# A change to a kernel

A Trainium2 kernel in raw Bass. Each change is traced through the code before it is run; then its result is given, and at the end why.

## The inputs

From the reference program:

~~~python
D_MODEL = 1024
BATCH = 1
SEQ = 256
DEPTH = 1
DN_HEADS = 8
DN_HEAD_DIM = 128
DN_WIDTH = DN_HEADS * DN_HEAD_DIM
DN_CONV = 4
DN_CHUNK = 64
MOBA_HEADS = 8
MOBA_HEAD_DIM = 128
MOBA_WIDTH = MOBA_HEADS * MOBA_HEAD_DIM
MOBA_BLOCK = 256
MOBA_TOPK = 3
MOBA_QCHUNK = 16
REL_BUCKETS = 32
REL_MAX_DIST = 2048
N_BRANCH = 2
SPLITS = (3 * DN_WIDTH, DN_WIDTH, DN_HEADS, DN_HEADS, 3 * MOBA_WIDTH, MOBA_WIDTH, N_BRANCH * D_MODEL)
D_IN_PROJ = sum(SPLITS)
NORM_EPS = 1e-6
NEG_INF = -1e30
kernel_name = 'hybrid_deltanet_moba_block'
_drawn_inputs = setup_inputs
def setup_inputs(seed: int = 0) -> dict:
    key = jax.random.key(seed)
    ks = jax.random.split(key, 12)
    f32 = jnp.float32
    x = jax.random.normal(ks[0], (BATCH, SEQ, D_MODEL), f32)
    norm_pre_w = 1.0 + 0.1 * jax.random.normal(ks[1], (D_MODEL,), f32)
    w_in = jax.random.normal(ks[2], (D_MODEL, D_IN_PROJ), f32) * D_MODEL ** -0.5
    b_gate = 0.1 * jax.random.normal(ks[3], (N_BRANCH * D_MODEL,), f32)
    conv_w = jax.random.normal(ks[4], (DN_CONV, 3 * DN_WIDTH), f32) * DN_CONV ** -0.5
    dn_a_log = jnp.log(jax.random.uniform(ks[5], (DN_HEADS,), f32, minval=1.0, maxval=16.0))
    dt = jnp.exp(jax.random.uniform(ks[6], (DN_HEADS,), f32, minval=math.log(1e-3), maxval=math.log(1e-1)))
    dn_dt_bias = dt + jnp.log(-jnp.expm1(-dt))
    dn_onorm_w = 1.0 + 0.1 * jax.random.normal(ks[7], (DN_HEAD_DIM,), f32)
    rel_bias = 0.5 * jax.random.normal(ks[8], (REL_BUCKETS, MOBA_HEADS), f32)
    w_branch = jax.random.normal(ks[9], (N_BRANCH, DN_WIDTH, D_MODEL), f32) * DN_WIDTH ** -0.5
    w_out = jax.random.normal(ks[10], (D_MODEL, D_MODEL), f32) * D_MODEL ** -0.5
    norm_post_w = 1.0 + 0.1 * jax.random.normal(ks[11], (D_MODEL,), f32)
    return {'x': x, 'norm_pre_w': norm_pre_w, 'w_in': w_in, 'b_gate': b_gate, 'conv_w': conv_w,
            'dn_a_log': dn_a_log, 'dn_dt_bias': dn_dt_bias, 'dn_onorm_w': dn_onorm_w,
            'rel_bias': rel_bias, 'w_branch': w_branch, 'w_out': w_out, 'norm_post_w': norm_post_w}
def setup_inputs(seed=0):
    import zlib
    import numpy as np
    out = dict(_drawn_inputs(seed))
    spreads = {}
    factors = {}
    for name, (base, spread) in spreads.items():
        noise = np.random.default_rng([zlib.crc32(name.encode()), seed]).standard_normal(out[name].shape)
        drawn = base * np.exp(spread * noise) if base else spread * noise
        out[name] = __import__('jax').numpy.asarray(drawn.astype(out[name].dtype))
    for name, factor in factors.items():
        out[name] = (out[name] * factor).astype(out[name].dtype)
    return out
~~~

## The kernel

This version passes the check below. Parts that the changes do not touch are left out, as marked.

~~~python
from contextlib import ExitStack
import numpy as np
import concourse.bass as bass
from concourse import mybir
F32 = mybir.dt.float32
F32R = mybir.dt.float32r
ALU = mybir.AluOpType
ACT = mybir.ActivationFunctionType
AX_X = mybir.AxisListType.X
P = 128
HALF = P // 2
D = 1024
SEQ = 256
NC = SEQ // P
KT = D // P
HEADS = 8
EPS = 1e-6
NEG_INF = -1e30
BUCKETS, MAX_DIST = 32, 2048
SCALE = float(P) ** -0.5
CONV = 4
BLK = 32
NBLK = P // BLK
SLOTS = 4
LEAD = 2
WARM = 8
FIRST = "KVKKKVKKKKVVVVVV"
K_TILES = [n for n, kind in enumerate(FIRST) if kind == "K"]
V_TILES = [n for n, kind in enumerate(FIRST) if kind == "V"]
EARLY = 12
GATES_A = len(FIRST)
HEAD0 = GATES_A + EARLY
PER_HEAD = 6
GATES_B = HEAD0 + HEADS * PER_HEAD
BRANCH0 = GATES_B + 2 * KT - EARLY
# ... lines 36 to 54 left out
def shape_constants():
# ... lines 56 to 60 left out
    half = BUCKETS // 2
    far = np.maximum(dist, 1).astype(np.float32)
    large = half + (np.log(far / np.float32(half)) / np.float32(np.log(MAX_DIST / half))
                    * np.float32(BUCKETS - half)).astype(np.int32)
    bucket = np.where(dist < half, np.maximum(dist, 0), np.minimum(large, BUCKETS - 1))
# ... lines 66 to 70 left out
def build(nc, x, norm_pre_w, w_in, b_gate, conv_w, dn_a_log, dn_dt_bias, dn_onorm_w, rel_bias, w_branch, w_out,
          norm_post_w, consts, onehot, out):
    with ExitStack() as ctx:
        def sb(name, shape, dt=F32):
            return ctx.enter_context(nc.sbuf_tensor(name, shape, dt))
        def sem(name):
            return ctx.enter_context(nc.semaphore(name))
        banks = ctx.enter_context(nc.psum_tensor("banks", [P, 8 * 512], F32))
        bank = [banks[:, 512 * i:512 * i + 512] for i in range(8)]
        bA, bB, bC, bD, bE, bF = bank[2:]
        raw = sb("raw", [P, SLOTS, D])
        w_hi = sb("w_hi", [P, SLOTS, D], F32R)
        w_lo = sb("w_lo", [P, SLOTS, D], F32R)
# ... lines 84 to 87 left out
        vec = sb("vec", [P, ROWS])
        vec_half = sb("vec_half", [P, ROWS])
        won = sb("won", [P, 1])
        wbd = sb("wbd", [P, KT, 2 * HEADS])
        wbd2 = sb("wbd2", [P, KT, 4 * HEADS], F32R)
# ... lines 93 to 100 stand in the diff
        gt = sb("gt", [P, 12, NC, HEADS])
        tab = sb("tab", [P, 11, HEADS])
        ng = sb("ng", [P, NC, HEADS])
        grow = sb("grow", [HEADS, SEQ])
        ssqk = sb("ssqk", [P, NC, HEADS])
        tk = sb("tk", [P, 2, NC, HEADS])
        power = sb("power", [P, 2, NC, 2])
        acc = sb("acc", [P, 2, SEQ])
        tacc = sb("tacc", [P, 2, SEQ])
        kT_all = sb("kT_all", [P, HEADS, SEQ])
        k0_all = sb("k0_all", [P, HEADS, P])
        act = sb("act", [P, 2, 2, SEQ])
        bT = sb("bT", [P, 2, SEQ])
        tz = sb("tz", [P, 2, SEQ])
        gza = sb("gza", [P, 2, SEQ])
        gzb = sb("gzb", [P, SEQ])
        th_a = sb("th_a", [P, KT, SEQ])
        late = EARLY - KT
        th_E = sb("th_E", [P, late + HEADS, SEQ])
# ... lines 120 to 126 left out
        junk = sb("junk", [P, 512])
        so = sb("so", [P, 8])
        lac = sb("lac", [P, 2, 2, P])
        sc = sb("sc", [P, BIAS_W])
# ... lines 131 to 138 stand in the diff
        def two(start):
            return sub[:, start:start + 256].rearrange("p (c n) -> p c n", c=NC)
        u2, xl, oo, on = [two(0), two(256)], two(512), two(768), two(1024)
        v0, v0d, s1, r1, qs, v1 = (sub[:, 1280 + P * i:1280 + P * i + P] for i in range(6))
        th_b = th_E[:, 0:KT, :]
        E_all = th_E[:, late:late + HEADS, :].rearrange("p h (c n) -> p h c n", c=NC)
        E_flat = th_E[:, late:late + HEADS, :].rearrange("p h n -> p (h n)")
        la_all = xin[:].rearrange("p c n -> p (c n)").rearrange("p (h c n) -> p h c n", h=HEADS, c=NC)
        climbing = xin[:].rearrange("p c n -> p (c n)").rearrange("p (h n) -> p h n", h=HEADS)
# ... lines 148 to 153 stand in the diff
        flat_bias = bias[:].rearrange("p h n -> p (h n)")
        bias_rows = nc.dram_tensor("bias_rows", [HEADS, BIAS_W], F32, kind="Internal").ap()
        g_rows = nc.dram_tensor("g_rows", [HEADS, SEQ], F32, kind="Internal").ap()
        m_blocks = nc.dram_tensor("m_blocks", [HEADS * NC, NBLK, BLK, BLK], F32, kind="Internal").ap()
# ... lines 158 to 164 left out
        def one(a):
            return a.rearrange("p (a n) -> p a n", a=1)
        def chunks(a):
            return a.rearrange("p (c n) -> p c n", c=NC)
        def lo_done(n):
            return 2 if isinstance(n, int) and n == 0 else n + 3
# ... lines 171 to 185 left out
        s_bT = sem("s_bT")
# ... lines 187 to 204 left out
        s_gate_th = sem("s_gate_th")
# ... lines 206 to 211 left out
        s_gz = sem("s_gz")
# ... lines 213 to 215 left out
        s_hi = sem("s_hi")
# ... lines 217 to 225 left out
        s_lo = sem("s_lo")
        s_m2 = sem("s_m2")
        s_m32 = sem("s_m32")
        s_m_hi = sem("s_m_hi")
# ... lines 230 to 264 left out
        s_raw = [sem(f"s_raw{i}") for i in range(SLOTS)]
# ... lines 266 to 283 left out
        s_tile = sem("s_tile")
        s_turned = sem("s_turned")
        s_tz = sem("s_tz")
# ... lines 287 to 301 left out
        s_ya32 = sem("s_ya32")
        s_yb32 = sem("s_yb32")
        s_yhi_a = sem("s_yhi_a")
        s_yhi_b = sem("s_yhi_b")
# ... lines 306 to 311 stand in the diff
            for c in range(NC):
                sp.dma_start(xin[:, c, :], x[0, c * P:(c + 1) * P, :]).then_inc(s_x_in[c], 16)
            sp.dma_start(cst[:, 0:P], consts[:, 0:P]).then_inc(s_ident, 16)
            sp.dma_start(rows[0:R_GATE, :], conv_w.rearrange("k (t p) -> (k t) p", p=P)).then_inc(s_rows, 16)
# ... lines 316 to 318 left out
            def load(n, t, src):
                if t % 2 == 0 and not (isinstance(n, int) and n < SLOTS):
                    sp.wait_ge(s_lo, n)
                slot = t % SLOTS
                sp.dma_start(raw[:, slot, :].rearrange("p (k n) -> p k n", k=src.shape[1]), src).then_inc(s_raw[slot], 16)
# ... lines 324 to 342 left out
            for g in range(EARLY):
                load(GATES_A + g, GATES_A + g, w_tile(COL_GATE + P * g))
            for h in range(HEADS):
                for t in range(PER_HEAD):
                    n = HEAD0 + PER_HEAD * h + t
                    load(n, n, w_tile(HEAD_COLS[t] + P * h))
            for g in range(EARLY, 2 * KT):
                load(GATES_B + g - EARLY, GATES_B + g - EARLY, w_tile(COL_GATE + P * g))
            with sp.Fori(0, KT // 2) as i:
                for t in range(4):
                    load(BRANCH0 + i * 4 + t, t, w_branch[1 - t % 2][:, bass.ds((i * 2 + t // 2) * P, P)]
# ... lines 354 to 356 left out
            for k in range(KT):
# ... lines 358 to 367 left out
        def _(pool):
# ... lines 369 to 410 left out
            def mask_decay(half):
                pool.wait_ge((s_E_in, s_E_in2)[half], 16)
                part = E_all[:, 4 * half:4 * half + 4].rearrange("p h c n -> p (h c) n")
# ... lines 414 to 416 left out
            def store_blocks(half):
                pool.wait_ge(s_la, 8 * half + 8)
                for b in range(NBLK):
                    part = slice(BLK * b, BLK * b + BLK)
# ... lines 421 to 485 left out
            for b in range(NBLK):
                part = slice(BLK * b, BLK * b + BLK)
# ... lines 488 to 531 left out
        def _(sa):
            ac = nc.scalar.activation
# ... lines 534 to 541 left out
            ac(flat_bias[:, D:D + D // 2], xin[:, 1, 0:D // 2], ACT.Square,
               accum_out=tiny[:, 1:2]).then_inc(s_pre_sq[1], 1)
            sa.wait_ge(s_pre_r, 3)
            ac(xn[:, 0, :], xin[:, 0, :], ACT.Copy, scale=tiny[:, 2:3]).then_inc(s_pre_x[0], 1)
            sa.wait_ge(s_vec, 2)
            split_hi(0, 0, 1)
            for k in range(KT):
                sa.wait_ge(s_hT, k + 1)
                ac(h_hi[:, k, :], bank[k][:, 0:SEQ], ACT.Copy, scale=vec[:, R_PRE + k:R_PRE + k + 1]).then_inc(s_h_hi, 1)
            split_hi(1, 1, 1)
            sa.wait_ge(s_bd_w, 16)
            nc.scalar.copy(wbd2[:, :, 0:2 * HEADS], wbd[:]).then_inc(s_bd_hi, 1)
            def gates(S):
                if S == 7:
                    sa.wait_ge(s_bd, 1)
                    ac(gt[:, 0], bd[:, :, 0:HEADS], ACT.Tanh, scale=0.5).then_inc(s_ga, 1)
                    sa.wait_ge(s_gv, 2)
                    ac(gt[:, 2], gt[:, 1], ACT.Abs).then_inc(s_ga, 1)
                    sa.wait_ge(s_ga, 2)
                    ac(gt[:, 3], gt[:, 2], ACT.Exp, scale=-1.0).then_inc(s_ga, 1)
                    sa.wait_ge(s_small, 32)
                    ac(tiny[:, 16:24], alog[:], ACT.Exp).then_inc(s_ga, 1)
                    sa.wait_ge(s_gs, 1)
                    ac(gt[:, 5], gt[:, 4], ACT.Ln).then_inc(s_ga, 1)
                elif S == 13:
                    sa.wait_ge(s_gc, 3)
                    ac(tab[:, 7, :], tab[:, 5, :], ACT.Exp).then_inc(s_tab, 1)
                    ac(tab[:, 8, :], gt[:, 9, 0], ACT.Exp).then_inc(s_tab, 1)
            def decay(i):
                h, c = i // NC, i % NC
                sa.wait_ge(s_Em, h // 4 + 1)
                ac(E_all[:, h, c, :], E_all[:, h, c, :], ACT.Exp, bias=ng[:, c, h:h + 1]).then_inc(s_E, 1)
            def key_front(j, s):
                a = j % 2
                if s == 0:
                    sa.wait_ge(s_tile, K_TILES[j] + 1)
                    if j >= 2:
                        sa.wait_ge(s_kact, j - 1)
                    ac(acc[:, a, :], bank[a][:, 0:SEQ], ACT.Copy, scale=tap(CONV - 1, 1, j)).then_inc(s_tap0, 1)
                elif s == 2:
                    sa.wait_ge(s_tap, 3 * j + 3)
                    ac(tacc[:, a, :], acc[:, a, :], ACT.Tanh, scale=0.5).then_inc(s_tanh, 1)
            def key_tokens(j):
                sa.wait_ge(s_kt_p, j + 1)
                ps = bD[:, 0:256]
                for c in range(NC):
                    if j or c:
                        sa.wait_ge(s_ksq, 2 * j + c)
                    ac(junk[:, 0:P], ps[:, P * c:P * c + P], ACT.Square,
                       accum_out=ssqk[:, c, j:j + 1]).then_inc(s_ksq, 1)
                nc.scalar.copy(k0_all[:, j, :], ps[:, 0:P]).then_inc(s_k0, 1)
            def value_front(i):
                group, c = i // NC, i % NC
# ... lines 595 to 606 stand in the diff
                t, ps = s // 3 - 1, bank[n % 2][:, 0:SEQ]
# ... lines 608 to 630 stand in the diff
                    sa.wait_ge(s_v_p, g + 1)
                    sa.wait_ge(s_vn, HEADS // 2)
                    if g >= 2:
                        sa.wait_ge(s_r1, g - 1)
                    for c in range(NC):
                        ac(vb[:, c, :], bA[:, P * c:P * c + P], ACT.Copy, scale=tab[:, 2 + c, g:g + 1]).then_inc(s_vb, 1)
# ... lines 637 to 639 left out
                    for c in range(NC):
                        if g or c:
                            sa.wait_ge(s_qsq, 2 * g + c)
                        ac(junk[:, P:2 * P], bB[:, P * c:P * c + P], ACT.Square,
                           accum_out=ssq[:, c:c + 1]).then_inc(s_qsq, 1)
                elif s == 17:
                    sa.wait_ge(s_nmx, g + 1)
                    ac(sc[:, 0:256], sc[:, 0:256], ACT.Exp, bias=mx[:, 2:3], accum_out=mx[:, 4:5]).then_inc(s_pexp, 1)
                    ac(sc[:, 256:384], sc[:, 256:384], ACT.Exp, bias=mx[:, 3:4],
                       accum_out=mx[:, 5:6]).then_inc(s_pexp, 1)
                elif s == 19:
                    sa.wait_ge(s_rsum, g + 1)
                    ac(sc[:, 0:256], sc[:, 0:256], ACT.Copy, scale=mx[:, 6:7]).then_inc(s_pn, 1)
                    ac(sc[:, 256:384], sc[:, 256:384], ACT.Copy, scale=mx[:, 7:8]).then_inc(s_pn, 1)
                elif s == 22:
                    sa.wait_ge(s_pt_p, g + 1)
                    nc.scalar.copy(pt[:], bB[:, 0:BIAS_W]).then_inc(s_pt, 1)
                elif s == 26:
                    sa.wait_ge(s_yb32, g + 1)
                    nc.scalar.copy(y_hi[:, 1, g:g + 1, :], one(y32[:, 1, :])).then_inc(s_yhi_b, 1)
            def stage_w(g, s):
                if s == 1:
                    sa.wait_ge(s_v0_p, g + 1)
                    ac(v0d, bE[:, 0:P], ACT.Copy, scale=tab[:, 6, g:g + 1]).then_inc(s_v0, 1)
                    ac(v0, bE[:, 0:P], ACT.Copy, scale=tab[:, 0, g:g + 1]).then_inc(s_v0, 1)
                elif s == 3:
                    sa.wait_ge(s_s1_p, g + 1)
                    nc.scalar.copy(s1, bE[:, 0:P]).then_inc(s_s1, 1)
                elif s == 4:
# ... lines 669 to 671 left out
                    ac(junk[:, 256:384], oo[:, 0, :], ACT.Square, scale=P ** -0.5, accum_out=so[:, 0:1]).then_inc(s_so, 1)
                elif s == 5:
                    sa.wait_ge(s_qs_p, g + 1)
                    ac(qs, bF[:, P:2 * P], ACT.Copy, scale=tab[:, 7, g:g + 1]).then_inc(s_qs, 1)
                elif s == 8:
                    sa.wait_ge(s_v1_p, g + 1)
                    ac(v1, bE[:, 0:P], ACT.Copy, scale=tab[:, 1, g:g + 1]).then_inc(s_v1, 1)
                elif s == 11:
                    sa.wait_ge(s_oo, 2 * g + 2)
                    sa.wait_ge(s_so, 2 * g + 1)
                    ac(junk[:, 256:384], oo[:, 1, :], ACT.Square, scale=P ** -0.5,
                       accum_out=so[:, 1:2]).then_inc(s_so, 1)
                elif s == 13:
                    sa.wait_ge(s_f, 2 * g + 2)
                    for c in range(NC):
                        ac(on[:, c, :], oo[:, c, :], ACT.Copy, scale=so[:, 6 + c:7 + c]).then_inc(s_on, 1)
                elif s == 15:
                    sa.wait_ge(s_ya32, g + 1)
                    nc.scalar.copy(y_hi[:, 0, g:g + 1, :], one(y32[:, 0, :])).then_inc(s_yhi_a, 1)
            for S in range(3 * BRANCH0):
                n, part = S // 3, S % 3
                gates(S)
                for j in range(HEADS):
                    key_front(j, S - 3 * K_TILES[j] - 3)
# ... lines 696 to 704 left out
                for g in range(HEADS):
                    stage_w(g, S - W0 - UW_STRIDE * g)
                    stage_a(g, S - A0 - A_STRIDE * g)
                    if 3 <= S - A0 - A_STRIDE * g < 3 + A_STRIDE:
# ... lines 709 to 723 stand in the diff
                        nc.scalar.copy(m_hi[:, bass.ds(d, 1), :], m32.rearrange("p (a n) -> p a n", a=1)).then_inc(s_m_hi, 1)
            for k in range(KT - LEAD):
                split_hi(OUT0 + k + LEAD, k + LEAD, (OUT0 + k + LEAD) // SLOTS + 1)
            for b in range(2 * NC):
                sa.wait_ge(s_o_p, b + 1)
                ac(squares, bank[2 + b], ACT.Square, scale=D ** -0.5,
# ... lines 730 to 732 left out
        def _(ve):
            v = nc.vector
            def split_lo(n, t):
                ve.wait_ge(s_hi, n + 1)
                if not (isinstance(n, int) and n < SLOTS):
                    ve.wait_ge(s_tile, n - SLOTS + 1)
                cols = slice(0, D)
                v.tensor_tensor(w_lo[:, t % SLOTS, cols], raw[:, t % SLOTS, cols],
                                w_hi[:, t % SLOTS, cols].bitcast(F32), ALU.subtract).then_inc(s_lo, 1)
            v.memset(acc[:, 0, :], 0.0).then_inc(s_zero, 1)
            ve.wait_ge(s_x_in[1], 16)
            v.tensor_tensor_reduce(flat_bias[:, D + D // 2:2 * D], xin[:, 1, D // 2:],
                                   xin[:, 1, D // 2:], 1.0, 0.0, ALU.mult, ALU.add, tiny[:, 4:5]).then_inc(s_pre_sq[1], 1)
            ve.wait_ge(s_vec_p, 1)
            v.tensor_copy(vec[:], bank[7][:, 0:ROWS]).then_inc(s_vec, 1)
            ve.wait_ge(s_vec, 1)
            v.tensor_scalar(vec_half[:], vec[:], 0.5, None, ALU.mult).then_inc(s_vec, 1)
            ve.wait_ge(s_pre_r, 5)
            v.tensor_scalar(xn[:, 1, :], xin[:, 1, :], tiny[:, 3:4], None, ALU.mult).then_inc(s_pre_x[1], 1)
            def first_lo(n, half, signal):
                cols = slice(D // 2 * half, D // 2 * half + D // 2)
                ve.wait_ge(s_hi, n + 1)
                v.tensor_tensor(w_lo[:, n, cols], raw[:, n, cols], w_hi[:, n, cols].bitcast(F32),
                                ALU.subtract).then_inc(signal, 1)
            first_lo(0, 0, s_lo)
            for k in range(KT):
                ve.wait_ge(s_h_hi, k + 1)
                v.scalar_tensor_tensor(out=h_lo[:, k, :], in0=bank[k][:, 0:SEQ], scalar=vec[:, R_PRE + k:R_PRE + k + 1],
                                       in1=h_hi[:, k, :].bitcast(F32), op0=ALU.mult, op1=ALU.subtract).then_inc(s_h_lo, 1)
            ve.wait_ge(s_lo, 2)
            first_lo(1, 0, s_lo)
            first_lo(1, 1, s_lo)
# ... lines 765 to 767 left out
            v.tensor_scalar(won[:], vec[:, R_ON:R_ON + 1], -0.5, None, ALU.mult).then_inc(s_vec, 1)
            def gates(S):
                if S == 5:
                    ve.wait_ge(s_bd_m, 1)
                    v.tensor_copy(bd_T, bA[0:4 * HEADS, 0:SEQ]).then_inc(s_bd_t, 1)
# ... lines 773 to 805 left out
            def key_front(j, s):
# ... lines 807 to 812 left out
                elif s == 3:
                    ve.wait_ge(s_tanh, j + 1)
                    v.scalar_tensor_tensor(out=kT_all[:, j, :], in0=tacc[:, a, :], scalar=1.0, in1=acc[:, a, :],
                                           op0=ALU.add, op1=ALU.mult).then_inc(s_kact, 1)
            def similarity(j):
# ... lines 818 to 823 left out
                for c in range(NC):
                    ps = (bA, bC)[j % 2][:, P * c:P * c + P]
                    v.scalar_tensor_tensor(out=la_all[:, j, c, :], in0=ps, scalar=tab[:, c, j:j + 1],
                                           in1=E_all[:, j, c, :], op0=ALU.mult, op1=ALU.mult).then_inc(s_la, 1)
            def blocks(start, size):
                return sub[:, start:start + 2 * 528].rearrange("p (b x) -> p b x", b=2)[:, :, 0:size]
            def substitution(i):
                if i == 0:
# ... lines 832 to 839 left out
                    v.tensor_tensor(share, pairs[:, :, :, 1, 0:16], above.to_broadcast([P, 2, 7, 16]),
                                    ALU.mult).then_inc(s_mdiag, 1)
                    ve.wait_ge(s_mdiag, 2)
                    v.tensor_tensor(pairs[:, :, :, 0, 0:16], pairs[:, :, :, 0, 0:16], share, ALU.add).then_inc(s_mdiag, 1)
# ... lines 844 to 859 left out
                v.tensor_tensor(term, solved.to_broadcast(shape), rows_m.to_broadcast(shape), ALU.mult).then_inc(s_sub, 1)
                ve.wait_ge(s_sub, 2 * i + 1)
                v.tensor_reduce(t0.rearrange("p m k -> p k m")[:, low:low + count, m:m + cols], term, AX_X,
                                ALU.add).then_inc(s_sub, 1)
            def front(h, s):
                n = HEAD0 + PER_HEAD * h + s // 3 - 1
                t, ps = s // 3 - 1, bank[n % 2]
                if t < 2 and s % 3 < 2:
                    base = 24 + 6 * h + 3 * t
# ... lines 869 to 875 stand in the diff
                        ve.wait_ge(s_qs_p, h - 1)
# ... lines 877 to 885 stand in the diff
                    ve.wait_ge(s_A_p, g + 1)
                    if g >= 2:
                        ve.wait_ge(s_o1_p, g - 1)
                    v.tensor_tensor(at, chunks(bA[:, 0:256]), E_all[:, g], ALU.mult).then_inc(s_A, 1)
                elif s == 15:
# ... lines 891 to 895 left out
                    v.scalar_tensor_tensor(out=sc[:, 0:256], in0=bC[:, 0:256], scalar=SCALE, in1=bias[:, g, :],
                                           op0=ALU.mult, op1=ALU.add).then_inc(s_sc, 1)
                    v.scalar_tensor_tensor(out=sc[:, 256:384], in0=bC[:, 256:384], scalar=SCALE, in1=bias[:, g, P:2 * P],
                                           op0=ALU.mult, op1=ALU.add).then_inc(s_sc, 1)
# ... lines 900 to 904 left out
                    v.tensor_scalar(mx[:, 2:4], mx[:, 0:2], -1.0, None, ALU.mult).then_inc(s_nmx, 1)
# ... lines 906 to 908 left out
                elif s == 25:
                    ve.wait_ge(s_pv_p, g + 1)
                    ve.wait_ge(s_gz, 2 * g + 2)
                    if g:
                        ve.wait_ge(s_ylo_b, g)
                    v.scalar_tensor_tensor(out=y32[:, 1, :], in0=bA[:, 0:SEQ], scalar=0.5, in1=gzb[:],
                                           op0=ALU.mult, op1=ALU.mult).then_inc(s_yb32, 1)
                elif s == 27:
                    ve.wait_ge(s_yhi_b, g + 1)
                    v.tensor_tensor(y_lo[:, 1, g:g + 1, :], one(y32[:, 1, :]),
                                    y_hi[:, 1, g:g + 1, :].bitcast(F32), ALU.subtract).then_inc(s_ylo_b, 1)
# ... lines 920 to 957 left out
            def stage_w(g, s):
# ... lines 959 to 961 left out
                elif s == 5:
                    ve.wait_ge(s_ks_p, g + 1)
                    ve.wait_ge(s_vb, 2 * g + 2)
                    v.scalar_tensor_tensor(out=r1, in0=bE[:, 0:P], scalar=tab[:, 7, g:g + 1], in1=vb2[:, g % 2, 1, :],
                                           op0=ALU.mult, op1=ALU.add).then_inc(s_r1, 1)
                elif s == 10:
                    ve.wait_ge(s_o1_p, g + 1)
                    ve.wait_ge(s_qs, g + 1)
                    v.tensor_tensor(oo[:, 1, :], bF[:, 0:P], qs, ALU.add).then_inc(s_oo, 1)
                elif s == 14:
# ... lines 972 to 974 left out
                    ve.wait_ge(s_gz, 2 * g + 1)
                    v.scalar_tensor_tensor(out=y32[:, 0, :], in0=bF[:, 0:SEQ], scalar=won[:], in1=gza[:, g % 2, :],
                                           op0=ALU.mult, op1=ALU.mult).then_inc(s_ya32, 1)
                elif s == 16:
                    ve.wait_ge(s_yhi_a, g + 1)
                    v.tensor_tensor(y_lo[:, 0, g:g + 1, :], one(y32[:, 0, :]),
                                    y_hi[:, 0, g:g + 1, :].bitcast(F32), ALU.subtract).then_inc(s_ylo_a, 1)
            for S in range(3 * BRANCH0):
                n, part = S // 3, S % 3
                gates(S)
                for j in range(HEADS):
                    key_front(j, S - 3 * K_TILES[j] - 3)
# ... lines 987 to 990 left out
                    stage_u(g, S - U0 - UW_STRIDE * g)
                    stage_a(g, S - A0 - A_STRIDE * g)
                    if 3 <= S - A0 - A_STRIDE * g < 3 + A_STRIDE:
                        front(g, S - A0 - A_STRIDE * g)
# ... lines 995 to 1013 stand in the diff
                        v.tensor_tensor(m32, m2[:, 0, :], m2[:, 1, :], ALU.add).then_inc(s_m32, 1)
                        ve.wait_ge(s_m_hi, d + 2)
                        v.tensor_tensor(m_lo[:, bass.ds(d, 1), :], one(m32), m_hi[:, bass.ds(d, 1), :].bitcast(F32),
                                        ALU.subtract).then_inc(s_m_lo, 1)
            for k in range(KT - LEAD):
                split_lo(OUT0 + k + LEAD, k + LEAD)
            ve.wait_ge(s_post, 16)
            for c in range(NC):
                for e in range(2):
                    cols = slice(512 * e, 512 * e + 512)
                    ve.wait_ge(s_o_sq, 2 * c + e + 1)
                    v.tensor_tensor(res[:, c, cols], bank[2 + 2 * c + e], post[:, cols], ALU.mult).then_inc(s_o_w, 1)
                ve.wait_ge(s_o_w, 2 * c + 2)
                ve.wait_ge(s_o_r, c + 1)
                ve.wait_ge(s_raw[c], 16 * (TILES // SLOTS + 1))
                for e in range(2):
                    cols = slice(512 * e, 512 * e + 512)
                    v.scalar_tensor_tensor(out=res[:, c, cols], in0=res[:, c, cols], scalar=tiny[:, 30 + c:31 + c],
                                           in1=raw[:, c, cols], op0=ALU.mult, op1=ALU.add).then_inc(s_o_f, 1)
        @block.tensor
        def _(pe):
            mm = nc.tensor.matmul
            tp = nc.tensor.transpose
            pe.wait_ge(s_zero, 1)
            for n in range(WARM):
                if n == WARM - 3:
                    pe.wait_ge(s_rows, 64)
                    pe.wait_ge(s_ident, 16)
                    tp(bank[7][:, 0:ROWS], rows[0:ROWS, :], ident[0:ROWS, 0:ROWS]).then_inc(s_vec_p, 1)
                mm(bank[6][:, 0:SEQ], acc[:, 0, 0:P], acc[:, 0, :], start=True, stop=True)
            for c in range(NC):
                pe.wait_ge(s_pre_x[c], 1)
            for k in range(KT):
                if k == 7:
                    pe.wait_ge(s_vec, 1)
                for c in range(NC):
                    last = tp(bank[k][:, P * c:P * c + P], xn[:, c, P * k:P * k + P], ident)
                last.then_inc(s_hT, 1)
            def gates(S):
                if S == 4:
                    pe.wait_ge(s_bd_s, 1)
                    pe.wait_ge(s_h_lo, KT)
                    for k in range(KT):
                        for h_part in (h_hi, h_lo):
                            last = mm(bA[0:4 * HEADS, 0:SEQ], wbd2[:, k, :], h_part[:, k, :],
                                      start=k == 0 and h_part is h_hi, stop=k == KT - 1 and h_part is h_lo)
                    last.then_inc(s_bd_m, 1)
                elif S == 6:
                    pe.wait_ge(s_bd_t, 1)
                    for c in range(NC):
                        last = tp(bA[:, 256 + 4 * HEADS * c:256 + 4 * HEADS * (c + 1)], bd_T[:, P * c:P * c + P],
                                  ident[0:4 * HEADS, 0:4 * HEADS])
                    last.then_inc(s_bd_p, 1)
                    pe.wait_ge(s_hot, 32)
                    pe.wait_ge(s_relb, 1)
                    mm(bB[0:HEADS, 0:BIAS_W], relb[:], hot, start=True, stop=True).then_inc(s_bias_p, 1)
                elif S == 12:
# ... lines 1071 to 1073 left out
                    for c in range(NC):
                        mm(bB[0:HEADS, P * c:P * c + P], tab[:, 9 + c, :], tri, start=True, stop=True)
                    mm(bA[:, 0:16], tri, tab[:, 9:11, :], start=True, stop=True)
                    mm(bA[:, 16:32], ones, tab[:, 9:11, :], start=True, stop=True).then_inc(s_gc_p, 1)
            def third(n, t, part, right_hi, right_lo, first_tile=False, out_bank=None):
                ps = bank[t % 2 if out_bank is None else out_bank][:, 0:SEQ]
                slot = t % SLOTS
                if part == 0:
                    pe.wait_ge(s_hi, n + 1)
                    pe.wait_ge(s_lo, lo_done(n) if not isinstance(n, int) or n != 1 else 3)
                elif isinstance(n, int) and n == 1:
                    pe.wait_ge(s_lo, 4)
                for i in range(8 * part, 8 * part + 8):
                    k, which = i // 3, i % 3
                    if first_tile and which == 0:
                        pe.wait_ge(s_h_lo, max(k, 1) + 1)
                    w = (w_lo if which == 2 else w_hi)[:, slot, P * k:P * k + P]
                    r = (right_lo if which == 1 else right_hi)[:, k, :]
# ... lines 1092 to 1097 stand in the diff
                if part == 0:
                    pe.wait_ge(s_hi, n + 1)
                    pe.wait_ge(s_lo, lo_done(n))
                for m in range(4 * part, 4 * part + 4):
                    kk, c, which = m // 6, m // 3 % 2, m % 3
                    if group == 1 and q == 0 and m == 3:
                        pe.wait_ge(s_vtok, 1)
                    left = (h_lo if which == 2 else h_hi)[:, 2 * q + kk, P * c:P * c + P]
                    right = (w_lo if which == 1 else w_hi)[:, slot, 512 * kk:512 * kk + 512]
                    last = mm(((bE, bF), (bB, bE))[group][c], left, right, start=q == 0 and kk == 0 and which == 0,
                              stop=q == 3 and kk == 1 and which == 2)
                    if q == 3 and kk == 1 and which == 2 and c == 0:
                        last.then_inc(s_vg_p, 1)
                if part == 2:
                    last.then_inc(s_tile, 1)
                    if q == 3:
                        pe.wait_ge(s_tile, n + 1)
                        pe.sem_inc(s_vg_p, 1)
            def bank_free(n):
                if n < GATES_A:
                    j = K_TILES.index(n)
                    if j >= 2:
                        pe.wait_ge(s_tap, 3 * (j - 1))
                elif n < HEAD0:
                    g = n - GATES_A
                    if g < 2:
                        pe.wait_ge(s_tap, 3 * (HEADS - 1 + g))
                    else:
                        pe.wait_ge(s_gate_th, g - 1)
                elif n < GATES_B:
                    h, t = (n - HEAD0) // PER_HEAD, (n - HEAD0) % PER_HEAD
                    if t < 2:
# ... lines 1130 to 1136 stand in the diff
                        pe.wait_ge(s_bT, 2 * h + t - 3)
# ... lines 1138 to 1146 stand in the diff
                    pe.wait_ge(s_k0, j)
                else:
                    pe.wait_ge(s_h_lo, KT)
                for c in range(NC):
                    last = tp(bD[:, P * c:P * c + P], kT_all[:, j, P * c:P * c + P], ident)
                last.then_inc(s_kt_p, 1)
            def similarity(j):
# ... lines 1154 to 1157 left out
                for c in range(NC):
                    k = kT_all[:, j, P * c:P * c + P]
                    last = mm((bA, bC)[j % 2][:, P * c:P * c + P], k, k, start=True, stop=True)
                last.then_inc(s_G_p, 1)
            def stage_a(g, s):
                p = g % 2
                q_T, v_T = act[:, p, 0, :], act[:, p, 1, :]
                if s == 11:
                    pe.wait_ge(s_act, g + 1)
                    if g:
                        pe.wait_ge(s_yb32, g)
# ... lines 1169 to 1172 left out
                    for c in range(NC):
                        last = tp(bA[:, P * c:P * c + P], v_T[:, P * c:P * c + P], ident)
                    last.then_inc(s_v_p, 1)
                    for c in range(NC):
                        last = tp(bB[:, P * c:P * c + P], q_T[:, P * c:P * c + P], ident)
                    last.then_inc(s_q_p, 1)
                elif s == 13:
                    pe.wait_ge(s_vb, 2 * g + 2)
                    for c in range(NC):
                        last = mm(bA[:, P * c:P * c + P], kT_all[:, g, P * c:P * c + P],
                                  q_T[:, P * c:P * c + P], start=True, stop=True)
                    last.then_inc(s_A_p, 1)
                elif s == 14:
                    pe.wait_ge(s_bT, 2 * g + 2)
                    if g:
                        pe.wait_ge(s_sc, 2 * g)
                    mm(bC[:, 0:256], bT[:, 1, P:2 * P], bT[:, 0, :], start=True, stop=True)
                    mm(bC[:, 256:384], bT[:, 1, 0:P], bT[:, 0, 0:P], start=True, stop=True).then_inc(s_sc_p, 1)
# ... lines 1191 to 1196 left out
                elif s == 24:
                    pe.wait_ge(s_pt, g + 1)
                    pe.wait_ge(s_A, g + 1)
                    mm(bA[:, 0:256], vtok_all[:, 0, P * g:P * g + P], pt[:, 0:256], start=True, stop=False,
                       skip_group_check=True)
                    mm(bA[:, P:2 * P], vtok_all[:, 1, P * g:P * g + P], pt[:, 256:384], start=False, stop=True,
                       skip_group_check=True).then_inc(s_pv_p, 1)
            def stage_u(g, s):
# ... lines 1205 to 1218 left out
                elif s == 6:
                    pe.wait_ge(s_u12, 2 * g + 2)
                    mm(bD[:, 2 * P:3 * P], lac[:, g % 2, 1, :], T[:, :, 0:HALF], start=True, stop=True).then_inc(s_x_p, 1)
                elif s == 9:
                    pe.wait_ge(s_x, 5 * g + 5)
                    pe.wait_ge(s_u, 6 * g + 4)
                    mm(bD[:, 3 * P:4 * P], xl[:, 1, :], U[:, :, HALF:], start=True, stop=True).then_inc(s_d_p, 1)
            def stage_w(g, s):
                U, at, vb, p = u2[g % 2], at2[:, g % 2], vb2[:, g % 2], g % 2
                if s == 0:
# ... lines 1229 to 1232 left out
                    mm(bE[:, 0:P], U[:, 0, :], vb[:, 0, :], start=True, stop=True).then_inc(s_v0_p, 1)
                elif s == 2:
                    pe.wait_ge(s_v0, 2 * g + 2)
                    mm(bE[:, 0:P], k0_all[:, g, :], v0d, start=True, stop=True).then_inc(s_s1_p, 1)
                    pe.wait_ge(s_A, g + 1)
                    if g:
                        pe.wait_ge(s_ya32, g)
                    mm(bF[:, 0:P], at[:, 0, :], v0, start=True, stop=True).then_inc(s_o0_p, 1)
                elif s == 4:
                    pe.wait_ge(s_s1, g + 1)
                    mm(bE[:, 0:P], kT_all[:, g, P:2 * P], s1, start=True, stop=True).then_inc(s_ks_p, 1)
                    pe.wait_ge(s_oo, 2 * g + 1)
                    mm(bF[:, P:2 * P], act[:, p, 0, P:2 * P], s1, start=True, stop=True).then_inc(s_qs_p, 1)
                elif s == 7:
                    pe.wait_ge(s_r1, g + 1)
                    mm(bE[:, 0:P], U[:, 1, :], r1, start=True, stop=True).then_inc(s_v1_p, 1)
                elif s == 9:
                    pe.wait_ge(s_v1, g + 1)
                    pe.wait_ge(s_qs, g + 1)
                    mm(bF[:, 0:P], at[:, 1, :], v1, start=True, stop=True).then_inc(s_o1_p, 1)
                elif s == 14:
                    pe.wait_ge(s_on, 2 * g + 2)
                    pe.wait_ge(s_oo, 2 * g + 2)
                    for c in range(NC):
                        last = tp(bF[:, P * c:P * c + P], on[:, c, :], ident)
                    last.then_inc(s_ot_p, 1)
            for S in range(3 * BRANCH0):
                n, part = S // 3, S % 3
# ... lines 1261 to 1267 left out
                    stage_u(g, S - U0 - UW_STRIDE * g)
                    stage_a(g, S - A0 - A_STRIDE * g)
                if n < GATES_A and FIRST[n] == "V":
                    value_third(n, part)
# ... lines 1272 to 1288 stand in the diff
                              w[:, (OUT0 + k) % SLOTS, 512 * e:512 * e + 512],
                              start=k == 0 and m is m_hi and w is w_hi, stop=k == KT - 1 and m is m_lo)
                return last
            for k in range(KT - SLOTS):
                pe.wait_ge(s_hi, OUT0 + k + 1)
                pe.wait_ge(s_lo, lo_done(OUT0 + k))
                pe.wait_ge(s_m_lo, k + 1)
                for c in range(NC):
                    for e in range(2):
                        last = out_products(k, c, e)
                last.then_inc(s_tile, 1)
            for c in range(NC):
                for halves in ((range(2),) if c == 0 else ((0,), (1,))):
                    for k in range(KT - SLOTS, KT):
                        if c == 0:
                            pe.wait_ge(s_hi, OUT0 + k + 1)
                            pe.wait_ge(s_lo, lo_done(OUT0 + k))
                            pe.wait_ge(s_m_lo, k + 1)
                        for e in halves:
                            last = out_products(k, c, e)
                            if k == KT - 1:
                                last.then_inc(s_o_p, 1)
_INS = ['x', 'norm_pre_w', 'w_in', 'b_gate', 'conv_w', 'dn_a_log', 'dn_dt_bias', 'dn_onorm_w', 'rel_bias',
        'w_branch', 'w_out', 'norm_post_w']
def kernel(**inputs):
# ... lines 1314 to 1321 left out
    args.append(nc.dram_tensor("out_0_dram", (1, SEQ, D), F32, kind="ExternalOutput").ap())
# ... lines 1323 to 1325 left out
~~~

## The check

Each version is built for the chip and then run in the instruction-level simulator with its race detector on. The run must end, and the outputs must be finite and agree with the reference within bounds. A version can fail by a data race, a semaphore race, a deadlock, NaN or inf, wrong values, a read of memory that it has not written, or a refusal by the build. The simulator fills memory that was never written with NaN and refuses most reads of bytes that still belong to an earlier tile.

## Change 1, to the kernel above

~~~diff
--- before.py
+++ after.py
@@ -93,8 +93,7 @@
         bd_lo = sb("bd_lo", [P, NC, 2 * HEADS])
         alog = sb("alog", [P, HEADS])
         dtb = sb("dtb", [P, HEADS])
-        h_hi = sb("h_hi", [P, KT, SEQ], F32R)
-        h_lo = sb("h_lo", [P, KT, SEQ], F32R)
+        h_parts = sb("h_parts", [P, KT, 2, SEQ], F32R)
         bias = sb("bias", [P, HEADS, SEQ])
         tiny = sb("tiny", [P, 32])
         bd = sb("bd", [P, NC, 2 * HEADS])
@@ -131,8 +130,7 @@
         mx = sb("mx", [P, 8])
         pt = sb("pt", [P, BIAS_W])
         y32 = sb("y32", [P, 2, SEQ])
-        y_hi = sb("y_hi", [P, 2, HEADS, SEQ], F32R)
-        y_lo = sb("y_lo", [P, 2, HEADS, SEQ], F32R)
+        y_parts = sb("y_parts", [P, 2, HEADS, 2, SEQ], F32R)
         m0 = sub[:, 0:D]
         t0 = sub[:, D:D + 512].rearrange("p (m k) -> p m k", k=BLK)
         products = sub[:, D + 512:2 * D + 512]
@@ -148,6 +146,8 @@
         m2, m32 = acc, tacc[:, 0, :]
         squares = T_all[:].rearrange("p h c n -> p (h c n)")[:, 0:512]
         post = vtok_all[:, 0, :]
+        h_hi, h_lo = h_parts[:, :, 0, :], h_parts[:, :, 1, :]
+        y_hi, y_lo = y_parts[:, :, :, 0, :], y_parts[:, :, :, 1, :]
         m_hi, m_lo = h_hi, h_lo
         hot, brow, rows = sc[0:BUCKETS + 1, :], pt[0:HEADS, :], y32[:, 0, 0:P]
         bd_T = y32[0:4 * HEADS, 1, :]
@@ -306,6 +306,13 @@
         s_ylo_a = sem("s_ylo_a")
         s_ylo_b = sem("s_ylo_b")
         s_zero = sem("s_zero")
+        s_b_lo = sem("s_b_lo")
+        s_gate_lo = sem("s_gate_lo")
+        s_gate_sum = sem("s_gate_sum")
+        s_m_part = sem("s_m_part")
+        s_z_lo = sem("s_z_lo")
+        s_m_sum = sem("s_m_sum")
+        s_z_sum = sem("s_z_sum")
         block = ctx.enter_context(nc.Block())
         @block.sync
         def _(sp):
@@ -595,12 +602,19 @@
                 sa.wait_ge(s_vg_p, i + 1)
                 nc.scalar.copy(vtok_all[:, c, 512 * group:512 * group + 512],
                                ((bE, bF), (bB, bE))[group][c]).then_inc(s_vtok, 1)
-            def gate_front(g):
+            def gate_front(g, half=0):
                 n = GATES_A + g if g < EARLY else GATES_B + g - EARLY
-                sa.wait_ge(s_tile, n + 1)
-                if g >= EARLY:
+                th = th_a[:, g, :] if g < KT else th_b[:, g - KT, :]
+                if g < EARLY:
+                    sa.wait_ge(s_tile, n + 1)
+                elif half == 0:
+                    sa.wait_ge(s_tile, n + 1)
                     sa.wait_ge(s_A, g - EARLY + 1)
-                ac((th_a[:, g, :] if g < KT else th_b[:, g - KT, :]), bank[n % 2][:, 0:SEQ], ACT.Tanh, scale=0.5,
+                    nc.scalar.copy(th, bank[n % 2][:, SEQ:]).then_inc(s_gate_lo, 1)
+                    return
+                else:
+                    sa.wait_ge(s_gate_sum, g - EARLY + 1)
+                ac(th, bank[n % 2][:, 0:SEQ] if g < EARLY else th, ACT.Tanh, scale=0.5,
                    bias=vec_half[:, R_GATE + g:R_GATE + g + 1]).then_inc(s_gate_th, 1)
             def front(h, s):
                 n = HEAD0 + PER_HEAD * h + s // 3 - 1
@@ -608,23 +622,30 @@
                 if s == 8:
                     sa.wait_ge(s_tap, 24 + 6 * h + 6)
                     ac(tacc[:], acc[:], ACT.Tanh, scale=0.5).then_inc(s_tanh, 1)
-                if s % 3:
-                    return
-                sa.wait_ge(s_tile, n + 1)
-                if t < 2:
+                if t < 2 and s % 3 == 0:
+                    sa.wait_ge(s_tile, n + 1)
                     if t == 0:
                         sa.wait_ge(s_kact, HEADS)
                         if h:
                             sa.wait_ge(s_act, h)
                     ac(acc[:, t, :], ps, ACT.Copy, scale=tap(CONV - 1, 2 * t, h)).then_inc(s_tap0, 1)
-                elif t < 4:
+                elif 2 <= t < 4 and s % 3 == 0:
+                    sa.wait_ge(s_tile, n + 1)
                     if t == 2 and h:
                         sa.wait_ge(s_sc_p, h)
-                    nc.scalar.copy(bT[:, t - 2, :], ps).then_inc(s_bT, 1)
-                else:
+                    nc.scalar.copy(bT[:, t - 2, :], bank[n % 2][:, SEQ:]).then_inc(s_b_lo, 1)
+                elif t >= 4 and s % 3 == 0:
+                    sa.wait_ge(s_tile, n + 1)
+                    if t == 4 and h >= 2:
+                        sa.wait_ge(s_ya32, h - 1)
+                    elif t == 5 and h:
+                        sa.wait_ge(s_yb32, h)
+                    nc.scalar.copy(gza[:, h % 2, :] if t == 4 else gzb[:], bank[n % 2][:, SEQ:]).then_inc(s_z_lo, 1)
+                elif t >= 4 and s % 3 == 1:
                     if h:
                         sa.wait_ge(s_gz, 2 * (h - 1) + t - 3)
-                    ac(tz[:, t - 4, :], ps, ACT.Tanh, scale=0.5).then_inc(s_tz, 1)
+                    sa.wait_ge(s_z_sum, 2 * h + t - 3)
+                    ac(tz[:, t - 4, :], gza[:, h % 2, :] if t == 4 else gzb[:], ACT.Tanh, scale=0.5).then_inc(s_tz, 1)
             def stage_a(g, s):
                 vb = vb2[:, g % 2]
                 if s == 12:
@@ -709,15 +730,20 @@
                         front(g, S - A0 - A_STRIDE * g)
                 if part == 0 and 0 <= n - 1 - GATES_A < EARLY:
                     gate_front(n - 1 - GATES_A)
-                if part == 0 and n > GATES_B:
-                    gate_front(n - 1 - GATES_B + EARLY)
+                if part < 2 and n > GATES_B:
+                    gate_front(n - 1 - GATES_B + EARLY, part)
                 if part == 1:
                     split_hi(n + LEAD, n + LEAD, (n + LEAD) // SLOTS + 1)
-            gate_front(2 * KT - 1)
+            for half in range(2):
+                gate_front(2 * KT - 1, half)
             sa.sem_inc(s_m_hi, 1)
             with sa.Fori(0, KT // 2) as i:
                 for t in range(4):
                     split_hi(BRANCH0 + i * 4 + t + LEAD, t + LEAD, BRANCH0 // SLOTS + i + (t + LEAD) // SLOTS + 1)
+                    sa.wait_ge(s_tile, BRANCH0 + i * 4 + t + 1)
+                    if t % 2 == 0:
+                        sa.wait_ge(s_m32, i * 2 + t // 2 + 1)
+                    nc.scalar.copy(m2[:, t % 2, :], bank[t % 2][:, SEQ:]).then_inc(s_m_part, 1)
                     if t % 2:
                         d = i * 2 + t // 2
                         sa.wait_ge(s_m32, d + 2)
@@ -869,7 +895,10 @@
                     if s % 3 == 0:
                         ve.wait_ge(s_tap0, HEADS + 2 * h + t + 1)
                     conv(ps, t, 2 * t, h, base, ((1, 2), (3,))[s % 3])
-                elif s == 9:
+                elif 2 <= t < 4 and s % 3 == 0:
+                    ve.wait_ge(s_b_lo, 2 * h + t - 1)
+                    v.tensor_tensor(bT[:, t - 2, :], ps[:, 0:SEQ], bT[:, t - 2, :], ALU.add).then_inc(s_bT, 1)
+                if s == 9:
                     ve.wait_ge(s_tanh, HEADS + h + 1)
                     if h >= 2:
                         ve.wait_ge(s_A_p, h - 1)
@@ -877,9 +906,19 @@
                     v.scalar_tensor_tensor(out=act[:, h % 2], in0=tacc[:], scalar=1.0, in1=acc[:], op0=ALU.add,
                                            op1=ALU.mult).then_inc(s_act, 1)
                 elif t >= 4 and s % 3 == 0:
+                    ve.wait_ge(s_z_lo, 2 * h + t - 3)
+                    gz = gza[:, h % 2, :] if t == 4 else gzb[:]
+                    v.tensor_tensor(gz, ps[:, 0:SEQ], gz, ALU.add).then_inc(s_z_sum, 1)
+                elif t >= 4 and s % 3 == 2:
                     ve.wait_ge(s_tz, 2 * h + t - 3)
-                    v.scalar_tensor_tensor(out=(gza[:, h % 2, :] if t == 4 else gzb[:]), in0=tz[:, t - 4, :], scalar=1.0,
-                                           in1=ps[:, 0:SEQ], op0=ALU.add, op1=ALU.mult).then_inc(s_gz, 1)
+                    ve.wait_ge(s_z_sum, 2 * h + t - 3)
+                    gz = gza[:, h % 2, :] if t == 4 else gzb[:]
+                    v.scalar_tensor_tensor(out=gz, in0=tz[:, t - 4, :], scalar=1.0, in1=gz, op0=ALU.add,
+                                           op1=ALU.mult).then_inc(s_gz, 1)
+            def gate_front(g):
+                n = GATES_B + g - EARLY
+                ve.wait_ge(s_gate_lo, g - EARLY + 1)
+                v.tensor_tensor(th_b[:, g - KT, :], bank[n % 2][:, 0:SEQ], th_b[:, g - KT, :], ALU.add).then_inc(s_gate_sum, 1)
             def stage_a(g, s):
                 at = at2[:, g % 2]
                 if s == 14:
@@ -995,19 +1034,26 @@
                 for i in range(STEPS):
                     if SUB_AT[i] == S:
                         substitution(i)
+                if part == 0 and n > GATES_B:
+                    gate_front(n - 1 - GATES_B + EARLY)
                 if part == 2:
                     split_lo(n + LEAD, n + LEAD)
+            gate_front(2 * KT - 1)
             ve.sem_inc(s_m32, 1)
             ve.sem_inc(s_m2, 2)
+            ve.sem_inc(s_m_sum, 2)
             with ve.Fori(0, KT // 2) as i:
                 for t in range(4):
                     split_lo(BRANCH0 + i * 4 + t + LEAD, t + LEAD)
                     d = i * 2 + t // 2
                     ve.wait_ge(s_tile, BRANCH0 + i * 4 + t + 1)
-                    if t % 2 == 0:
-                        ve.wait_ge(s_m_hi, d + 1)
+                    ve.wait_ge(s_m_part, i * 4 + t + 1)
+                    v.tensor_tensor(m2[:, t % 2, :], bank[t % 2][:, 0:SEQ], m2[:, t % 2, :], ALU.add).then_inc(s_m_sum, 1)
+                    ve.wait_ge(s_m_sum, i * 4 + t + 3)
+                    if t < 2:
+                        ve.wait_ge(s_gate_th, 2 * KT)
                     v.scalar_tensor_tensor(out=one(m2[:, t % 2, :]), in0=(th_a if t % 2 else th_b)[:, bass.ds(d, 1), :],
-                                           scalar=1.0, in1=one(bank[t % 2][:, 0:SEQ]), op0=ALU.add,
+                                           scalar=1.0, in1=one(m2[:, t % 2, :]), op0=ALU.add,
                                            op1=ALU.mult).then_inc(s_m2, 1)
                     if t % 2:
                         ve.wait_ge(s_m2, 2 * (d + 2))
@@ -1092,6 +1138,23 @@
                     last = mm(ps, w, r, start=i == 0, stop=i == 23)
                 if part == 2:
                     last.then_inc(s_tile, 1)
+            def wide_third(n, t, part, right):
+                ps = bank[t % 2]
+                slot = t % SLOTS
+                if part == 0:
+                    pe.wait_ge(s_hi, n + 1)
+                    pe.wait_ge(s_lo, lo_done(n))
+                for i in ((0, 1, 2, 3, 4), (5, 6, 7, 8, 9), (10, 11, 12, 13, 14, 15))[part]:
+                    k = i // 2
+                    if i % 2 == 0:
+                        mm(ps, w_hi[:, slot, P * k:P * k + P], right[:, k], start=k == 0, stop=k == KT - 1)
+                    else:
+                        last = mm(ps[:, 0:SEQ], w_lo[:, slot, P * k:P * k + P], right[:, k, 0], start=False, stop=k == KT - 1,
+                                  skip_group_check=True)
+                if part == 2:
+                    last.then_inc(s_tile, 1)
+            def wide(n):
+                return n >= GATES_B or n >= HEAD0 and (n - HEAD0) % PER_HEAD >= 2
             def value_third(n, part):
                 i, slot = V_TILES.index(n), n % SLOTS
                 group, q = i // 4, i % 4
@@ -1130,7 +1193,7 @@
                         if h == 0:
                             pe.wait_ge(s_gate_th, EARLY - 1 + t)
                         else:
-                            pe.wait_ge(s_gz, 2 * (h - 1) + t + 1)
+                            pe.wait_ge(s_z_sum, 2 * (h - 1) + t + 1)
                     elif t < 4:
                         pe.wait_ge(s_tap, 24 + 6 * h + 3 * (t - 1))
                     else:
@@ -1138,9 +1201,9 @@
                 else:
                     g = n - GATES_B
                     if g < 2:
-                        pe.wait_ge(s_gz, 2 * (HEADS - 1) + g + 1)
+                        pe.wait_ge(s_z_sum, 2 * (HEADS - 1) + g + 1)
                     else:
-                        pe.wait_ge(s_gate_th, EARLY + g - 1)
+                        pe.wait_ge(s_gate_sum, g - 1)
             def key_tokens(j):
                 pe.wait_ge(s_kact, j + 1)
                 if j:
@@ -1272,17 +1335,20 @@
                 else:
                     if part == 0:
                         bank_free(n)
-                    third(n, n, part, h_hi, h_lo, first_tile=n == 0,
-                          out_bank=K_TILES.index(n) % 2 if n < GATES_A else None)
+                    if wide(n):
+                        wide_third(n, n, part, h_parts)
+                    else:
+                        third(n, n, part, h_hi, h_lo, first_tile=n == 0,
+                              out_bank=K_TILES.index(n) % 2 if n < GATES_A else None)
             with pe.Fori(0, KT // 2) as i:
                 for t in range(4):
-                    pe.wait_ge(s_m2, i * 4 + t + 1)
+                    pe.wait_ge(s_m_sum, i * 4 + t + 1)
                     if t < 2:
-                        pe.wait_ge(s_gate_th, 2 * KT - 1 + t)
+                        pe.wait_ge(s_gate_sum, 2 * KT - EARLY - 1 + t)
                     for part in range(3):
                         if part == 2 and t < 2:
                             pe.wait_ge((s_ylo_b, s_ylo_a)[t], HEADS)
-                        third(BRANCH0 + i * 4 + t, t, part, y_hi[:, 1 - t % 2], y_lo[:, 1 - t % 2])
+                        wide_third(BRANCH0 + i * 4 + t, t, part, y_parts[:, 1 - t % 2])
             def out_products(k, c, e):
                 for m, w in ((m_hi, w_hi), (m_hi, w_lo), (m_lo, w_hi)):
                     last = mm(bank[2 + 2 * c + e], m[:, k, P * c:P * c + P],
~~~

### Trace

1. Hunks in order.
- `h_hi`, `h_lo` become views of `h_parts` [P, KT, 2, SEQ]. `y_hi`, `y_lo` become views of `y_parts` [P, 2, HEADS, 2, SEQ]. Byte totals are unchanged.
- Seven semaphores are added.
- ScalarE: `gate_front` gains halves. `front` copies columns SEQ: of bank 0/1 into bT, gza or gzb, and tanh moves to s%3==1. The branch loop copies into `m2`.
- VectorE: adds `bank[:, 0:SEQ]` to those copies. gz moves to s%3==2, a `gate_front` is new, and the branch loop adds before multiplying.
- TensorE: `wide_third`, `wide`, new `bank_free` waits and new branch waits.

2. Views. `m_hi, m_lo = h_hi, h_lo` comes after both view lines, and the other printed uses sit in later engine bodies. `h_hi[:, k, :]` is [P, 256] at unit step. `y_hi[:, 1, g:g+1, :]` is [P, 1, 256]. The dtype stays F32R. Names resolve.

3. The arithmetic of `wide_third`. Parts 0, 1, 2 cover i = 0–4, 5–9, 10–15, so k runs 0–7, each with one even and one odd step. The even step multiplies `w_hi` by `right[:, k]`, [P, 2, 256], into 512 columns, one full bank. The odd step adds `w_lo` times `right[:, k, 0]` to columns 0:256. The result is hi·hi + lo·hi on the left and hi·lo on the right; their sum equals the old three terms.
Can the flags break it? Only k=0's wide product has start, so it clears the bank's bits before i=1 accumulates. At k=7 the wide product stops, then i=15 adds with start=False and `skip_group_check`. The Trainium skill's PSUM page says last_mm has no observable effect and that a matmul without first_mm adds where the bit is set, so i=15 adds. A 3-D moving operand with a 2-D output already appears in `mm(bA[:, 0:16], tri, tab[:, 9:11, :])`. Legal. `last` is the i=15 product, and matmuls complete in order, so `s_tile` covers the tile.

4. Which tiles are wide: HEAD0=28, GATES_B=76, BRANCH0=80. Wide tiles are t=2..5 of each head, 76–79, and the branches. Tap tiles (t<2) and early gates stay narrow, and their readers still use 0:SEQ.

5. bT. At s=9 ScalarE waits `s_tile` and, for h>0, `s_sc_p >= h`, so the previous head's score products have read bT. It copies and increments `s_b_lo`. VectorE waits `2*h + t - 1`: 1 and 2 for h=0, 15 and 16 for h=7. Then it adds and increments `s_bT`. TensorE for t=4 waits `s_bT >= 2*h+1`, which follows both readers of that bank. The VectorE branch changed to `if s == 9`; the add at s=9 precedes the act product, so neither is lost.

6. z path. At s=15 ScalarE writes gza, which only VectorE used to write. Is the old reader finished? It is the y32 product of head h-2, counted by `s_ya32`; the wait is h-1, exactly that head. For gzb the reader is head h-1 and the wait is `s_yb32 >= h`. That product runs at stage 25 of head h-1, seven steps into head h at a stride of 18, before s=18. The A_STRIDE and W0 lines are left out, but the base's VectorE already had to read gza[h%2] before overwriting it at front(h, 15), so the gza wait does not look forward either.

7. The z sequence: ScalarE `s_z_lo` at s=15, VectorE `s_z_sum` at 15, ScalarE tanh at 16, VectorE gz at 17; the second z uses 18, 18, 19, 20. For h=0 counts are 1 then 2; for h=7, 15 then 16. tanh reads gza after `s_z_sum`, and gz overwrites it after `s_tz`. tz reuse waits `s_gz >= 2*(h-1)+t-3`.
Does gz come too late for y32? stage_w s=2 on TensorE needs `s_A` from stage_a s=14, so stage_w s=14 lies at about stage_a 26 or later, past 17 and 20. The gzb product is at 25. No self-wait.

8. `bank_free`. Tile t<2 of head h reuses the bank of t+4 of head h-1; `s_z_sum >= 2*(h-1)+t+1` names it, and that VectorE read followed the ScalarE copy. Gates 76 and 77 wait 15 and 16. Gates 78 and 79 wait `s_gate_sum` 1 and 2, the sums of 76 and 77. Same bank each time.

9. Late gates. For n=77, part 0: ScalarE handles g=12, waits `s_tile` 77 and `s_A >= 1`, and copies into th_b[:, 4], which is E of head 0, whose score reader `s_A` counts. VectorE sums (count 1), and in part 1 ScalarE waits 1 and applies tanh in place. For g=15 both engines call after the loop; counts are 4, with `s_A >= 4`. Could the two lock each other? At S=237 VectorE first does stage 27 of head 7, needing ScalarE's stage 26 from S=236, then waits `s_gate_lo`, which ScalarE gives at the same S from tile 78. Of the gate sums, TensorE's tile 78 needs only sum 1, from S=231. No cycle.

10. Branch loop, ScalarE. i=0, t=0: `s_tile` 81 and `s_m32 >= 1`, met by VectorE's initial increment; it copies to m2[:, 0], i.e. acc. acc's last reader, head 7's act product, is ordered through `s_act`, TensorE's stage 11 and ScalarE's `s_v_p`. At t=2, `s_m32 >= 2` means d=0's sum has read both halves. At i=3, t=2, d=7 needs 8: initial 1 plus seven sums.

11. Branch loop, VectorE. `s_m_sum` starts at 2; at i=0, t=0 the add makes 3 and the wait is 3; at i=3, t=3 it makes 18 and waits 18. `s_m2` at t=1 waits 4 = 2+2. The removed `s_m_hi, d + 1` guarded m32 against ScalarE's copy; the m_lo of d-1 waits `s_m_hi, (d-1)+2`, the same number. For d=0 the ordering with the last tanh is now given by `s_gate_th >= 16`.

12. Branch loop, TensorE. t=0 waits `s_gate_sum >= 3` (tile 78, bank 0), t=1 waits 4. At i=0, t=2, `s_m_sum >= 3` is the sum of t=0; at i=1, t=0, 5 is the sum of t=2. Both bank readers are behind it. Is y_lo read early? Parts 0 and 1 reach only k=4, against k=4 lo and k=5 hi before; heads 5–7 fall in part 2 after the HEADS wait. Heads up to 4 precede VectorE's third gate sum in program order.

13. Progress: ScalarE issues split_hi of tile +2 before waiting for tile t, and VectorE likewise, so TensorE always has weights. ScalarE's t=1 copy precedes its m_hi wait.

14. Every count closes. The riskiest new access is ScalarE's write of gza/gzb, closed by `sa.wait_ge(s_ya32, h - 1)` and `sa.wait_ge(s_yb32, h)`; next is the m2 copy, closed by the `s_m32` wait. The remaining risk is in the group flags. The version is expected to pass.

Verdict before the run: it passes the check (chance of passing: 88 in 100).

### Result

The version passed the check. It also gave the right result on a Trainium2 chip.

## Why change 1 passed

A near version deadlocked:

~~~text
DeadlockException: Deadlock detected!
simulate(): machine quiescent with 29 timeline(s) still parked — deadlock:
  core 0 I-121: parked on SemWait { wait: SyncWait { sync_type: semaphore, id: 155, ant_name: Some("s_lo"), wait_mode: sem_ge_imm, wait_value: Some(38), wait_reg: None }, receive_overhead_ns: 0 }
  core 0 I-1941: parked on SemWait { wait: SyncWait { sync_type: semaphore, id: 207, ant_name: Some("s_sc_p"), wait_mode: sem_ge_imm, wait_value: Some(1), wait_reg: None }, receive_overhead_ns: 11 }
[cut]
~~~

From that version to this one:

~~~diff
--- before.py
+++ after.py
@@ -896,5 +896,8 @@
                         ve.wait_ge(s_tap0, HEADS + 2 * h + t + 1)
                     conv(ps, t, 2 * t, h, base, ((1, 2), (3,))[s % 3])
-                elif s == 9:
+                elif 2 <= t < 4 and s % 3 == 0:
+                    ve.wait_ge(s_b_lo, 2 * h + t - 1)
+                    v.tensor_tensor(bT[:, t - 2, :], ps[:, 0:SEQ], bT[:, t - 2, :], ALU.add).then_inc(s_bT, 1)
+                if s == 9:
                     ve.wait_ge(s_tanh, HEADS + h + 1)
                     if h >= 2:
@@ -903,7 +906,4 @@
                     v.scalar_tensor_tensor(out=act[:, h % 2], in0=tacc[:], scalar=1.0, in1=acc[:], op0=ALU.add,
                                            op1=ALU.mult).then_inc(s_act, 1)
-                elif 2 <= t < 4 and s % 3 == 0:
-                    ve.wait_ge(s_b_lo, 2 * h + t - 1)
-                    v.tensor_tensor(bT[:, t - 2, :], ps[:, 0:SEQ], bT[:, t - 2, :], ALU.add).then_inc(s_bT, 1)
                 elif t >= 4 and s % 3 == 0:
                     ve.wait_ge(s_z_lo, 2 * h + t - 3)
~~~

The easiest place to break is VectorE's `front` at s = 9. There `t = s // 3 - 1` gives 2 and `s % 3` gives 0, so one trip owes two things: the `bT` add for t = 2 and the `act` product. In the passing version the add ends its own chain and `if s == 9:` opens a new one, so both run and `s_bT` gains 2 per head.

In the near version the add stood after `elif s == 9:` as an `elif`, so the t = 2 trip never reached it. Only s = 12 incremented, leaving `s_bT` at 1 for head 0. TensorE's score stage waits `pe.wait_ge(s_bT, 2 * g + 2)`, which is 2, and only its matmuls give `s_sc_p`. That is the printed park on `s_sc_p` value 1; the message does not name the engine, likely VectorE before the first `sc` product. With VectorE stopped, `split_lo` stops, and the `s_lo` park at 38 is likely the load of tile 38 (`sp.wait_ge(s_lo, n)`).

The rule is from the code: exclusive branches run one body. Before the change ScalarE copied `bT` itself, so `elif s == 9` hid nothing. The other new hand-offs hold by counted waits, for example `s_z_sum` before the tanh and `s_m_sum` before bank reuse. The near version on a chip is not run.

The trace in hindsight. Step 5 decided it: it noted the change to `if s == 9` and that add and product both run at s = 9, which is exactly what the near version lost. Recounted and found right: `s_bT` 2 per head, `s_gate_sum` 4, `s_m_sum` 18, `s_m32` 8, `s_gate_th` 16. Step 6's stride and step 7's "lies at about stage_a 26" rested on left-out constants, as did the claim in step 12 that heads up to 4 precede the third gate sum, in so far as it concerns `y_lo` from `stage_w`. The result settles step 14's doubt about the group flags: the simulator run accepted them and the chip gave right values.

To carry over. When a step moves to another engine's `if`/`elif` chain keyed on a stage number, evaluate each condition at the shared stages (here s = 9, where t = 2) and count the increments per trip against the waits.
